# A change to a kernel

A Trainium2 kernel in Tile. Each change is traced through the code before it is run; then its result is given, and at the end why.

## The inputs

From the reference program:

~~~python
D_MODEL = 1024
BATCH = 1
SEQ = 256
DEPTH = 1
MEM_LEN = 256
D_MIX = D_MODEL
DSA_HEADS = 8
DSA_HEAD_DIM = 64
IDX_HEADS = 8
IDX_DIM = 32
TOPK_MAX = 256
Q_BLOCK = 128
GLA_HEADS = 4
GLA_DK = 64
GLA_DV = 128
GLA_GATE_RANK = 16
GLA_GATE_TEMP = 16.0
GLA_CHUNK = 64
ROPE_THETA = 500000.0
ROPE_FRACTION = 4
XATTN_HEADS = 4
XATTN_HEAD_DIM = D_MODEL // XATTN_HEADS
PEER_N_KEYS = 128
PEER_N_EXPERTS = PEER_N_KEYS * PEER_N_KEYS
PEER_HEADS = 8
PEER_D_KEY = 256
PEER_TOPK = 16
PEER_BLOCK = 128
LN_EPS = 1e-5
RMS_EPS = 1e-6
DEEPNORM_ALPHA = (2.0 * DEPTH) ** 0.25
DEEPNORM_BETA = (8.0 * DEPTH) ** -0.25
IN_SPLITS = (
    DSA_HEADS * DSA_HEAD_DIM,
    DSA_HEADS * DSA_HEAD_DIM,
    DSA_HEADS * DSA_HEAD_DIM,
    IDX_HEADS * IDX_DIM,
    IDX_DIM,
    IDX_HEADS,
    GLA_HEADS * GLA_DK,
    GLA_HEADS * GLA_DK,
    GLA_HEADS * GLA_DV,
    GLA_GATE_RANK,
    GLA_HEADS * GLA_DV,
)
IN_WIDTH = sum(IN_SPLITS)
kernel_name = "hybrid_dsa_gla_peer_deepnorm"
~~~

The reference program's inputs, by name, type and shape:

~~~text
x: float32 [1, 256, 1024]
positions: int32 [1, 256]
mem: float32 [1, 256, 1024]
w_in: float32 [1, 1024, 3384]
gla_gate_up: float32 [1, 16, 256]
gla_gate_bias: float32 [1, 256]
gla_norm_g: float32 [1, 128]
w_out: float32 [1, 1024, 1024]
ln_mix_g: float32 [1, 1024]
ln_mix_b: float32 [1, 1024]
xattn_w_q: float32 [1, 1024, 1024]
xattn_w_k: float32 [1, 1024, 1024]
xattn_w_v: float32 [1, 1024, 1024]
xattn_w_o: float32 [1, 1024, 1024]
ln_mem_g: float32 [1, 1024]
ln_mem_b: float32 [1, 1024]
peer_w_query: float32 [1, 1024, 2048]
peer_sub_keys_1: float32 [1, 128, 128]
peer_sub_keys_2: float32 [1, 128, 128]
peer_expert_down: float32 [1, 16384, 1024]
peer_expert_up: float32 [1, 16384, 1024]
ln_ffn_g: float32 [1, 1024]
ln_ffn_b: float32 [1, 1024]
~~~

## The kernel

This version passes the check below. Parts that the changes do not touch are left out, as marked.

~~~python
import itertools
import math
from contextlib import ExitStack
import numpy as np
import concourse.bacc as _bacc
import concourse.bass as bass
import concourse.tile as _tile
from concourse import mybir
from concourse._compat import with_exitstack
from concourse.bass_utils import run_bass_kernel_spmd
FT = mybir.dt.float32
FR = mybir.dt.float32r
BF = mybir.dt.bfloat16
I32 = mybir.dt.int32
U32 = mybir.dt.uint32
AF = mybir.ActivationFunctionType
OP = mybir.AluOpType
AX = mybir.AxisListType
PSUM = bass.MemoryType.PSUM
S, DM = 256, 1024
CD = 640
CH, CG = CD // 2, DM - CD
NEG = -1.0e30
GONE = -3.0e38
QP = 0
ND = 18
UGB = 4
KV = (3, 5, 7, 8, 9)
KL = 1
UM = (3, 2, 4)
ALPHA = 2.0 ** 0.25
MAGIC = 12582912.0
TWO_PI_1 = 6.28125
# ... lines 34 to 36 left out
PI_LIM = 3.1415925
@with_exitstack
def kernel_body(ctx: ExitStack, tc, I, out):
    nc = tc.nc
    vec, act, pe, gp = nc.vector, nc.scalar, nc.tensor, nc.gpsimd
    ctxA, ctxB, ctxP, ctxH = [ExitStack() for _ in range(4)]
    consts = ctx.enter_context(tc.tile_pool(name="consts", bufs=1))
    keep = ctx.enter_context(tc.tile_pool(name="keep", bufs=2))
    gath = ctx.enter_context(tc.tile_pool(name="gath", bufs=5))
    ugat = ctx.enter_context(tc.tile_pool(name="ugat", bufs=3))
    wpool = ctxA.enter_context(tc.tile_pool(name="wpool", bufs=3))
    pers = ctxA.enter_context(tc.tile_pool(name="pers", bufs=1))
    work = ctxA.enter_context(tc.tile_pool(name="work", bufs=1))
    small = ctxA.enter_context(tc.tile_pool(name="small", bufs=2))
    pmm = ctxP.enter_context(tc.tile_pool(name="pmm", bufs=4, space=PSUM))
    psm = ctxP.enter_context(tc.tile_pool(name="psm", bufs=4, space=PSUM))
    def mmt(name="mm"):
        return pmm.tile([128, 512], FT, tag="mm", name=name)
    def smt(name="sm"):
        return psm.tile([128, 512], FT, tag="sm", name=name)
    def load(pool, name, shape, dt=FT, src=None, tag=None, eng=None):
        t = pool.tile(shape, dt, name=name, tag=tag or name)
        (eng or nc.sync).dma_start(out=t, in_=I[name] if src is None else src)
        return t
    def bcast_row(ap, n):
        return bass.AP(tensor=ap.tensor, offset=ap.offset, ap=[[0, 128], [1, n]])
    def wget(nm):
        if nm in first:
            return first.pop(nm)
        src = I[nm]
        t = wpool.tile([128, 8, 256], FT, tag="w", name="w")
        nc.sync.dma_start(out=t[:, :, :src.shape[2]], in_=src)
        return t
    xT = wpool.tile([128, 8, S], FT, tag="w", name="xT")
    w0 = wpool.tile([128, 8, 256], FT, tag="w", name="w0")
# ... lines 72 to 74 left out
    first = {}
    first.update(w0a=w0, w0b=wget("w0b"))
    freq = load(pers, "freq", [128, 12])
    ident = load(consts, "ident", [128, 128])
    causn = load(pers, "causn", [128, 128])
    gup = load(pers, "gup", [16, 256])
    gbias = load(pers, "gbias", [128, 2])
    rst = load(pers, "rst", [128, 256])
    gmask = load(pers, "gmask", [128, 128], I32)
    ng = load(pers, "ng", [128, 128], src=bcast_row(I["ng"], 128))
    iot = load(consts, "iot", [128, 128])
    keysT = load(pers, "keysT", [128, 2, 128])
    kiT = pers.tile([128, S], FT, name="kiT")
    kT = pers.tile([128, 4, S], FT, name="kT")
    vD = pers.tile([128, 2, 512], FT, name="vD")
    xkT = pers.tile([128, 8, 256], FT, name="xkT")
    xv = pers.tile([128, 2, DM], FT, name="xv")
    attnz = pers.tile([128, 4, 128], FT, name="attnz")
    gp.memset(attnz, 0.0)
    state = [pers.tile([128, 2, 128], FT, name="st%d" % i) for i in range(3)]
    def rsqrt(dst, src, eps, n, small):
        a = small.tile([128, n], FT, tag="rsa%d" % n, name="rsa")
        y = small.tile([128, n], FT, tag="rsy%d" % n, name="rsy")
        t = small.tile([128, n], FT, tag="rst%d" % n, name="rst_")
        vec.tensor_scalar(a, src, float(eps), None, op0=OP.add)
        yi, ai = y.bitcast(I32), a.bitcast(I32)
        vec.tensor_scalar(yi, ai, 1, None, op0=OP.arith_shift_right)
        vec.tensor_scalar(yi, yi, -1, 0x5F3759DF, op0=OP.mult, op1=OP.add)
        for it in range(3):
            if n == 1:
                vec.scalar_tensor_tensor(t, y, a, y, op0=OP.mult, op1=OP.mult)
            else:
                vec.tensor_mul(t, y, y)
                vec.tensor_mul(t, t, a)
            vec.tensor_scalar(t, t, -0.5, 1.5, op0=OP.mult, op1=OP.add)
            vec.tensor_mul(dst if it == 2 else y, y, t)
    def norm_rows(row):
        gb = wpool.tile([128, 2, DM], FT, tag="w", name="ln")
        for i in range(2):
            nc.sync.dma_start(out=gb[:, i], in_=bcast_row(I["lnr"][row + i:row + i + 1, :], DM))
        return gb[:, 0], gb[:, 1]
    def layer_norm(r, gb, dst, small):
        st = small.tile([128, 2, 6], FT, tag="bn", name="bn")
        for i in range(2):
            vec.bn_stats(out=st[:, i], in_=r[:, i * 512:(i + 1) * 512])
        mv = small.tile([128, 2], FT, tag="mv", name="mv")
        vec.bn_aggr(out=mv, in_=st)
        rs = small.tile([128, 1], FT, tag="rs", name="rs")
        rsqrt(rs, mv[:, 1:2], 1e-5, 1, small)
        for i in range(2):
            js = slice(i * 512, (i + 1) * 512)
            vec.scalar_tensor_tensor(r[:, js], r[:, js], mv[:, 0:1], gb[0][:, js], op0=OP.subtract, op1=OP.mult)
            vec.scalar_tensor_tensor(dst[:, js], r[:, js], rs, gb[1][:, js], op0=OP.mult, op1=OP.add)
    def rotary(x, half, cs, sn, n):
        x1, x2 = x[:, :, 0:half], x[:, :, half:2 * half]
        cb = cs[:, None, :].to_broadcast([128, n, half])
        sb = sn[:, None, :].to_broadcast([128, n, half])
        t = [work.tile([128, n, half], FT, tag="ro%d%d" % (half, i), name="ro") for i in range(4)]
        vec.tensor_mul(t[0], x1, cb)
        vec.tensor_mul(t[1], x2, sb)
        vec.tensor_mul(t[2], x2, cb)
        vec.tensor_mul(t[3], x1, sb)
        vec.tensor_sub(x1, t[0], t[1])
        vec.tensor_add(x2, t[2], t[3])
    def softmax_rows(ps, scale, nh, nk, bias, p, h0, step=1):
        pv = ps[:, :nh * nk].rearrange("p (h s) -> p h s", h=nh)
        mx = small.tile([128, nh], FT, tag="mx%d" % nh, name="mx")
        nm = small.tile([128, nh], FT, tag="nm%d" % nh, name="nm")
        sm = small.tile([128, nh], FT, tag="sm%d" % nh, name="sm")
        if bias is not None:
            lm = work.tile([128, nh, nk], FT, tag="lm", name="lm")
            vec.tensor_tensor(lm, pv, bias[:, None, :nk].to_broadcast([128, nh, nk]), op=OP.add)
        else:
            lm = pv
        vec.tensor_reduce(out=mx, in_=lm, axis=AX.X, op=OP.max)
        vec.tensor_scalar(nm, mx, -scale, None, op0=OP.mult)
        for h in range(nh):
            act.activation(p[:, h0 + h * step, :nk], lm[:, h, :], AF.Exp, scale=scale, bias=nm[:, h:h + 1],
                           accum_out=sm[:, h:h + 1])
        vec.reciprocal(sm, sm)
        for h in range(nh):
            vec.tensor_scalar(p[:, h0 + h * step, :nk], p[:, h0 + h * step, :nk], sm[:, h:h + 1], None, op0=OP.mult)
    def split(src, n):
        hi = gath.tile([128, 4, n], FR, tag="gd", name="whi")
        lo = gath.tile([128, 4, n], FR, tag="gd", name="wlo")
        act.activation(hi, src, AF.Copy)
        vec.tensor_sub(lo, src, hi.bitcast(FT))
        return hi, lo
    def pair(name):
        return [wpool.tile([128, 8, S], FR, tag="sp", name=name + h, bufs=4) for h in "hl"]
    def split_to(x, cs, ts, src):
        act.activation(x[0][:, cs, ts], src, AF.Copy)
        vec.tensor_sub(x[1][:, cs, ts], src, x[0][:, cs, ts].bitcast(FT))
    def parts(a, b):
        return ((a[0], b[0]), (a[0], b[1]), (a[1], b[0]))
    def proj(xP, nms, ps):
        o = 0
        for nm in nms:
            w = wget(nm)
            n = I[nm].shape[2]
            for k in range(2):
                wp = split(w[:, 4 * k:4 * k + 4, :n], n)
                for b in range(2):
                    for c in range(4):
                        for m, (l, r) in enumerate(parts(xP, wp)):
                            pe.matmul(ps[b][:, o:o + n], lhsT=l[:, 4 * k + c, b * 128:(b + 1) * 128], rhs=r[:, c, :],
                                      start=(k == 0 and c == 0 and m == 0), stop=(k == 1 and c == 3 and m == 2))
            o += n
    def projT(nm, xP, ps):
        w = wget(nm)
        for k in range(2):
            wp = split(w[:, 4 * k:4 * k + 4, :], 256)
            products_T(wp[0], wp[1], xP, ps, k)
    def products_T(hi, lo, xP, ps, k):
        for e in range(2):
            for c in range(4):
                for m, (l, r) in enumerate(parts((hi, lo), xP)):
                    pe.matmul(ps[e][:, 0:S], lhsT=l[:, c, e * 128:(e + 1) * 128], rhs=r[:, 4 * k + c, :],
                              start=(k == 0 and c == 0 and m == 0), stop=(k == 1 and c == 3 and m == 2))
    def transpose8(src, x, b):
        for g in range(2):
            p = smt("tp")
            for i in range(4):
                c = 4 * g + i
                pe.transpose(p[:, i * 128:(i + 1) * 128], src[:, c * 128:(c + 1) * 128], ident)
            split_to(x, slice(4 * g, 4 * g + 4), TS[b], p.rearrange("p (c t) -> p c t", c=4))
    TS = [slice(0, 128), slice(128, 256)]
    B2 = range(2)
    def rr(*gens):
        gens = list(gens)
        while gens:
            for g in list(gens):
                if next(g, "end") == "end":
                    gens.remove(g)
            yield
    def two(fn):
        return rr(fn(0), fn(1))
    H2, PK = {}, {}
    V = [dict(), dict()]
    def angles(b):
        pos = load(small, "positions", [128, 1], I32, src=I["positions"][TS[b], :])
        cs = work.tile([128, 12], FT, tag="cs", name="cs", bufs=2)
        sn = work.tile([128, 12], FT, tag="sn", name="sn", bufs=2)
        pf = small.tile([128, 1], FT, tag="pf", name="pf")
        an = small.tile([128, 12], FT, tag="an", name="an")
        kk = small.tile([128, 12], FT, tag="kk", name="kk")
        vec.tensor_copy(pf, pos)
        vec.tensor_scalar(an, freq, pf, None, op0=OP.mult)
        vec.tensor_scalar(kk, an, 1.0 / (2.0 * math.pi), MAGIC, op0=OP.mult, op1=OP.add)
        vec.tensor_scalar(kk, kk, MAGIC, None, op0=OP.subtract)
        for cc in (TWO_PI_1, TWO_PI_2, TWO_PI_3):
            vec.scalar_tensor_tensor(an, kk, -cc, an, op0=OP.mult, op1=OP.add)
        vec.tensor_scalar(an, an, PI_LIM, -PI_LIM, op0=OP.min, op1=OP.max)
        act.activation(sn, an, AF.Sin)
        vec.scalar_tensor_tensor(an, an, -1.0, an, op0=OP.mult, op1=OP.max)
        vec.tensor_scalar(an, an, -1.0, math.pi / 2, op0=OP.mult, op1=OP.add)
        act.activation(cs, an, AF.Sin)
        V[b]["cs"], V[b]["sn"] = cs, sn
    def proj_in(nms, name, shape, n, bufs=2):
        ps = [mmt() for _ in B2]
        proj(xP, nms, ps)
        for b in B2:
            t = V[b][name]
            act.activation(t, ps[b][:, :n] if len(t.shape) == 2 else
                           ps[b][:, :n].rearrange("p (h d) -> p h d", d=t.shape[2]), AF.Copy)
    def index_keys(b):
        qi, ts = V[b]["qi"], TS[b]
        rotary(qi[:, :288].rearrange("p (h d) -> p h d", d=32), 4, V[b]["cs"][:, 8:12], V[b]["sn"][:, 8:12], 9)
        k4 = work.tile([128, 4, 32], FT, tag="k4", name="k4")
        vec.tensor_copy(k4, qi[:, None, 256:288].to_broadcast([128, 4, 32]))
        pt = smt("tp")
# ... lines 246 to 249 left out
        qiT = V[b]["qiT"] = work.tile([128, 2, 128], FT, tag="qiT", name="qiT", bufs=2)
        vec.tensor_copy(qiT, pt[:, 0:256].rearrange("p (a t) -> p a t", a=2))
        vec.tensor_copy(kiT[:, ts], pt[:, 256:384])
        glr = V[b]["glr"] = small.tile([16, 128], FT, tag="glr", name="glr")
        vec.tensor_copy(glr, pt[:16, 384:512])
    def index_select(b):
        ts, nk = TS[b], 128 * (b + 1)
        qiT, qi = V[b]["qiT"], V[b]["qi"]
        wi = small.tile([128, 8], FT, tag="wi", name="wi")
        vec.tensor_scalar(wi, qi[:, 288:296], 8 ** -0.5, None, op0=OP.mult)
        sc = V[b]["sc"] = work.tile([128, 256], FT, tag="sc", name="sc", bufs=2)
        for g in range(4):
# ... lines 262 to 266 left out
            rl = work.tile([128, 2, 256], FT, tag="rl", name="rl", bufs=2)
# ... lines 268 to 278 left out
        m8 = small.tile([128, 8], FT, tag="m8", name="m8")
# ... lines 280 to 288 left out
    def sparse_attention(b):
# ... lines 290 to 292 left out
        qT = work.tile([128, 4, 128], FT, tag="qT", name="qT", bufs=2)
        for i, dst in ((0, qT), (1, kT[:, :, ts])):
# ... lines 295 to 300 left out
        for gg in range(2):
            pp = work.tile([128, 4, 256], FT, tag="pp", name="pp", bufs=3)
# ... lines 303 to 311 left out
            for g in range(2):
# ... lines 313 to 317 left out
                pT = work.tile([128, 2, 2, 128], FT, tag="pT", name="pT", bufs=2)
# ... lines 319 to 328 left out
    def linear_attention(b):
        ts = TS[b]
        glr, gqk, gr, gv = V[b]["glr"], gqkT[:, :, ts], V[b]["gr"], V[b]["gv"]
# ... lines 332 to 335 left out
        gl = [work.tile([128, 4, 256], FT, tag="pp", name="gl", bufs=3) for _ in range(2)]
# ... lines 337 to 342 left out
        act.activation(za, za, AF.Exp, scale=-1.0)
        act.activation(za, za, AF.Ln, bias=1.0)
        vec.scalar_tensor_tensor(z, z, 0.0, za, op0=OP.min, op1=OP.subtract)
        bc = col(2).rearrange("p (a b c) -> p a b c", a=2, b=2)
        vec.tensor_tensor_scan(col(2), rst, col(0), 0.0, op0=OP.mult, op1=OP.add)
        bl = small.tile([128, 2, 2], FT, tag="bl", name="bl")
        vec.tensor_scalar(bl, bc[:, :, :, 63], 1.0 / 16, None, op0=OP.mult)
        dec = small.tile([128, 2, 2], FT, tag="dec", name="dec")
        act.activation(dec, bl, AF.Exp)
        e1, e2, e3 = [col(k).rearrange("p (a b c) -> p a b c", a=2, b=2) for k in (3, 4, 5)]
        act.activation(e1, bc, AF.Exp, scale=1.0 / 16)
        act.activation(e2, bc, AF.Exp, scale=-1.0 / 16)
# ... lines 355 to 359 left out
        qd = work.tile([128, 2, 128], FT, tag="qd", name="qd", bufs=2)
# ... lines 361 to 376 left out
        ket = work.tile([128, 2, 128], FT, tag="ket", name="ket")
# ... lines 378 to 415 left out
        sq = work.tile([128, 4, 128], FT, tag="rl", name="sq", bufs=2)
        ms = small.tile([128, 4], FT, tag="ms", name="ms")
# ... lines 418 to 420 left out
        rt = small.tile([128, 4], FT, tag="rr", name="rr")
        rsqrt(rt, ms, 1e-6, 4, small)
        yield
        yg = work.tile([128, 512], FT, tag="lm", name="yg")
# ... lines 425 to 427 left out
        sg = work.tile([128, 512], FT, tag="rl", name="sg", bufs=2)
        act.activation(sg, gr, AF.Exp, scale=-1.0)
        vec.tensor_scalar(sg, sg, 1.0, None, op0=OP.add)
# ... lines 431 to 433 left out
        pt = smt("tp")
# ... lines 435 to 438 left out
    def memory_keys():
# ... lines 440 to 449 left out
        for i in range(4):
# ... lines 451 to 454 left out
            yield
    def residual(xP_, nm, src, dst):
        for i in range(2):
            ps = [mmt() for _ in B2]
            proj(xP_, ["%s%d" % (nm, 2 * i), "%s%d" % (nm, 2 * i + 1)], ps)
            cs = slice(i * 512, (i + 1) * 512)
            for b in B2:
                vec.scalar_tensor_tensor(dst[b][:, cs], src[b][:, cs], ALPHA, ps[b], op0=OP.mult, op1=OP.add)
    def memory_attention(b):
        ts = TS[b]
        px = [None, None]
        for i in range(2):
            px[i] = work.tile([128, 4, 256], FT, tag="pp", name="px", bufs=3)
# ... lines 468 to 480 left out
            pT = work.tile([128, 2, 2, 128], FT, tag="pT", name="pT", bufs=2)
# ... lines 482 to 492 left out
    def pick(b, h0, n):
        ei, gt, sel = PK[b]["ei"], PK[b]["gt"], PK[b]["sel"]
        hs = slice(h0 * 16, (h0 + n) * 16)
        v = small.tile([128, n, 2, 16], FT, tag="v16", name="v16")
        ix = small.tile([128, n, 2, 16], U32, tag="i16", name="i16")
        ixf = small.tile([128, n, 2, 16], BF, tag="i16f", name="i16f")
        rows = [(S12[b, h0 + i][:, e, :], v[:, i, e, :], ix[:, i, e, :]) for i in range(n) for e in range(2)]
        yield from best16(rows, 3)
        act.copy(ixf, ix)
        cd = work.tile([128, n, 16, 16], FT, tag="lm", name="cd", bufs=1)
        for i in range(n):
            vec.tensor_tensor(cd[:, i], v[:, i, 0, :, None].to_broadcast([128, 16, 16]),
                              v[:, i, 1, None, :].to_broadcast([128, 16, 16]), op=OP.add)
        yield
        tv = small.tile([128, n, 16], FT, tag="tv", name="tv")
        tp = small.tile([128, n, 16], U32, tag="tpi", name="tpi")
        yield from best16([(cd[:, i].rearrange("p a b -> p (a b)"), tv[:, i], tp[:, i]) for i in range(n)], 2)
        ab = small.tile([128, 2, n * 16], U32, tag="ab", name="ab")
        abf = small.tile([128, 2, n * 16], BF, tag="abf", name="abf")
        tpf = tp.rearrange("p n r -> p (n r)")
        vec.tensor_scalar(ab[:, 0, :], tpf, 4, None, op0=OP.logical_shift_right)
        vec.tensor_scalar(ab[:, 1, :], tpf, 15, None, op0=OP.bitwise_and)
        act.copy(abf, ab)
        ohs = [work.tile([128, n, 16, 16], BF, tag="rl", name="oh", bufs=2) for _ in range(2)]
        for e in range(2):
            vec.tensor_tensor(ohs[e].rearrange("p n r c -> p (n r) c"),
                              abf[:, e, :, None].to_broadcast([128, n * 16, 16]),
                              iob[:, None, :].to_broadcast([128, n * 16, 16]), op=OP.is_equal)
            yield
        for e in range(2):
            for i in range(n):
                vec.tensor_tensor(ohs[e][:, i], ohs[e][:, i], ixf[:, i, e, None, :].to_broadcast([128, 16, 16]),
                                  op=OP.mult)
            yield
        for e in range(2):
            vec.tensor_reduce(out=sel[:, e, hs], in_=ohs[e].rearrange("p n r c -> p (n r) c"), axis=AX.X, op=OP.add)
            yield
        vec.scalar_tensor_tensor(ei[:, hs], sel[:, 0, hs], 128.0, sel[:, 1, hs], op0=OP.mult, op1=OP.add)
        nmx = small.tile([128, n], FT, tag="nmx", name="nmx")
        sm = small.tile([128, n], FT, tag="gsm", name="gsm")
        act.mul(nmx, tv[:, :, 0], -1.0)
        for i in range(n):
            h = h0 + i
            act.activation(gt[:, h * 16:(h + 1) * 16], tv[:, i], AF.Exp, bias=nmx[:, i:i + 1], accum_out=sm[:, i:i + 1])
        vec.reciprocal(sm, sm)
        gh = gt[:, hs].rearrange("p (n r) -> p n r", n=n)
        vec.tensor_tensor(gh, gh, sm[:, :, None].to_broadcast([128, n, 16]), op=OP.mult)
    def best16(rows, every):
        n = 0
        for k in range(2):
            ks = slice(8 * k, 8 * k + 8)
            for what in range(3 - k):
                for s, v, i in rows:
                    if what == 0:
                        vec.max(out=v[:, ks], in_=s)
                    elif what == 1:
                        vec.max_index(out=i[:, ks], in_max=v[:, ks], in_values=s)
                    else:
                        vec.match_replace(out=s, in_to_replace=v[:, ks], in_values=s, imm_value=GONE)
                    n += 1
                    if n % every == 0:
                        yield
    def picked(b):
        pt = smt("tp")
        for e in range(2):
            pe.transpose(pt[:, e * 128:(e + 1) * 128], PK[b]["sel"][:, e, :], ident)
        ixT = PK[b]["ixT"] = keep.tile([128, 128], FT, tag="ixT", name="ixT")
        nix = PK[b]["nix"] = keep.tile([128, 128], FT, tag="nix", name="nix")
        act.copy(ixT, pt[:, 0:128])
        act.mul(nix, pt[:, 128:256], -1.0)
    def take(g, n):
        for _ in range(n):
            next(g, None)
    def drain(*gens):
        for g in gens:
            for _ in g:
                pass
    xP = pair("xP")
    for k in range(2):
        split_to(xP, slice(4 * k, 4 * k + 4), slice(None), xT[:, 4 * k:4 * k + 4])
    for b in B2:
        V[b]["qi"] = work.tile([128, 312], FT, tag="qi", name="qi", bufs=2)
        V[b]["qk"] = work.tile([128, 16, 64], FT, tag="r1", name="qk", bufs=2)
        V[b]["gr"] = work.tile([128, 512], FT, tag="gr", name="gr", bufs=2)
        V[b]["gv"] = work.tile([128, 512], FT, tag="gv", name="gv", bufs=2)
        V[b]["v"] = vD[:, b, :]
        V[b]["q"], V[b]["k"] = V[b]["qk"][:, 0:8, :], V[b]["qk"][:, 8:16, :]
    proj_in(["w0a", "w0b"], "qi", None, 312)
    for b in B2:
        angles(b)
        index_keys(b)
    gqkT = work.tile([128, 4, S], FT, tag="gqk", name="gqkT")
    def proj_gqk():
        for i, nm in enumerate(("w4a", "w4b")):
            ps = [mmt(), mmt()]
            projT(nm, xP, ps)
            for e in range(2):
                act.copy(gqkT[:, 2 * i + e, :], ps[e][:, 0:S])
    sel2 = two(index_select)
    att = two(sparse_attention)
    gla = itertools.chain(linear_attention(0), linear_attention(1))
    proj_in(["w1a", "w1b"], "q", None, 512)
    take(sel2, 1)
    proj_in(["w2a", "w2b"], "k", None, 512)
    take(sel2, 1)
    proj_gqk()
    proj_in(["w3a", "w3b"], "v", None, 512)
    drain(sel2)
    xb = [load(work, "x", [128, DM], src=I["x"][TS[b], :], tag="xb%d" % b) for b in B2]
    yP = pair("yP")
    take(att, 1)
    proj_in(["w6a", "w6b"], "gv", None, 512)
    take(att, 1)
    proj_in(["w5a", "w5b"], "gr", None, 512)
    mk = memory_keys()
    for i in range(12):
        take(att, 1)
        take(gla, 1)
        take(mk, i in KV)
    drain(att, gla)
    r1 = [work.tile([128, DM], FT, tag="r1", name="r1", bufs=2) for _ in B2]
    gb = norm_rows(0)
    residual(yP, "wo", xb, r1)
    h1 = [work.tile([128, DM], FT, tag="xb%d" % b, name="h1") for b in B2]
    hP = pair("hP")
    take(mk, KL)
    for b in B2:
        layer_norm(r1[b], gb, h1[b], small)
        transpose8(h1[b], hP, b)
        take(mk, 1)
    drain(mk)
    xqT = wpool.tile([128, 8, S], FT, tag="sp", name="xqT", bufs=4)
    for i in range(4):
        ps = [mmt(), mmt()]
        projT("xq%d" % i, hP, ps)
        for e in range(2):
            act.copy(xqT[:, 2 * i + e, :], ps[e][:, 0:S])
    oP = pair("oP")
    drain(two(memory_attention))
    r2 = [work.tile([128, DM], FT, tag="r1", name="r2", bufs=2) for _ in B2]
    gb = norm_rows(2)
    residual(oP, "xo", h1, r2)
    h2P = pair("h2P")
    for b in B2:
        H2[b] = keep.tile([128, DM], FT, tag="h2", name="h2")
        layer_norm(r2[b], gb, H2[b], small)
        transpose8(H2[b], h2P, b)
    ctxP.close()
    pacc = ctx.enter_context(tc.tile_pool(name="pacc", bufs=1, space=PSUM))
    pwb = ctx.enter_context(tc.tile_pool(name="pwb", bufs=3, space=PSUM))
    ph2 = ctxH.enter_context(tc.tile_pool(name="ph2", bufs=1, space=PSUM))
    pmm = ctxP.enter_context(tc.tile_pool(name="pqm", bufs=2, space=PSUM))
    psm = pwb
    for b in B2:
        PK[b] = dict(ei=keep.tile([128, 128], I32, tag="ei", name="ei"),
                     gt=keep.tile([128, 128], FT, tag="gt", name="gt"),
                     wt=keep.tile([128, 128], FT, tag="wt", name="wt"),
                     dots=keep.tile([128, 128], FT, tag="dots", name="dots"),
                     sel=work.tile([128, 2, 128], FT, tag="qi", name="sel", bufs=2))
    S12 = {}
    s1b = [[work.tile([128, 4, 2, 128], FT, tag=t, name="s1b", bufs=n) for t, n in (("pp", 3), u)]
           for u in (("xb0", 1), ("xb1", 1))]
    def query(h):
        ps = [mmt(), mmt()]
        w = wget("pq%d" % h)
        for k in range(2):
            wp = wpool.tile([128, 2, 4, 256], FR, tag="sp", name="wp", bufs=4)
            act.activation(wp[:, 0], w[:, 4 * k:4 * k + 4], AF.Copy)
            (gp if 1 <= h <= QP else vec).tensor_sub(wp[:, 1], w[:, 4 * k:4 * k + 4], wp[:, 0].bitcast(FT))
            products_T(wp[:, 0], wp[:, 1], h2P, ps, k)
        pqT = work.tile([128, 2, S], FT, tag="gr", name="pqT", bufs=2)
        for e in range(2):
            act.copy(pqT[:, e, :], ps[e][:, 0:S])
        for b in B2:
            p = smt("ks")
            for e in range(2):
                pe.matmul(p[:, e * 128:(e + 1) * 128], lhsT=pqT[:, e, TS[b]], rhs=keysT[:, e, :],
                          start=True, stop=True)
            S12[b, h] = s1b[b][h // 4][:, h % 4]
            act.copy(S12[b, h], p[:, 0:256].rearrange("p (e n) -> p e n", e=2))
    junk = consts.tile([128, DM], BF, name="junk")
    def down(b):
        ei, dots, wt, gt = [PK[b][k] for k in ("ei", "dots", "wt", "gt")]
        hp = ph2.tile([128, DM], FT, tag="h2p", name="h2p")
        for c in range(2):
            act.copy(hp[:, c * 512:(c + 1) * 512], H2[b][:, c * 512:(c + 1) * 512])
        for k in range(128):
            g = gath.tile([128, DM], FT, tag="gd", name="gd")
            gp.indirect_dma_start(out=g, out_offset=None, in_=I["dn"],
                                  in_offset=bass.IndirectOffsetOnAxis(ap=ei[:, k:k + 1], axis=0))
            vec.tensor_tensor_reduce(out=junk, in0=g, in1=hp, scale=1.0, scalar=0.0, op0=OP.mult, op1=OP.add,
                                     accum_out=dots[:, k:k + 1])
            if k % 16 == 15:
                hs = slice(k - 15, k + 1)
                act.activation(wt[:, hs], dots[:, hs], AF.Gelu)
                vec.tensor_mul(wt[:, hs], wt[:, hs], gt[:, hs])
            yield
    def up_row(b, k, pool):
        g = pool.tile([128, CG], FT, tag="gu", name="gu")
        gp.indirect_dma_start(out=g, out_offset=None, in_=I["upg"],
                              in_offset=bass.IndirectOffsetOnAxis(ap=PK[b]["ei"][:, k:k + 1], axis=0))
        return g
    yg0 = pacc.tile([128, CG], FT, name="yg0")
    def up_rows_pe(b):
        for k in range(128):
            g = up_row(b, k, ugat)
            d = ugat.tile([128, 128], FT, tag="dg", name="dg")
            act.activation(d, ident, AF.Copy, scale=PK[b]["wt"][:, k:k + 1])
            pe.matmul(yg0, lhsT=d, rhs=g, start=(k == 0), stop=(k == 127))
            yield
    gd0, gd1, gu0 = down(0), down(1), up_rows_pe(0)
    iob = small.tile([128, 16], BF, tag="iob", name="iob", bufs=1)
    act.copy(iob, iot[:, 0:16])
    query(0)
    query(1)
    drain(pick(0, 0, 2))
    query(2)
    query(3)
    for i in range(1, 8):
        if i < 3:
            query(2 * i + 2)
            query(2 * i + 3)
        for j, _ in enumerate(pick(i // 4, 2 * (i % 4), 2)):
            take(gd0, j < ND)
            take(gu0, i > 1 and j % UM[0] < UM[1])
        if i == 3:
            picked(0)
    picked(1)
    drain(gd0)
    ctxP.close()
    ctxA.close()
    big = ctxB.enter_context(tc.tile_pool(name="big", bufs=1))
    ust = ctxB.enter_context(tc.tile_pool(name="ust", bufs=2))
    ugb = ctxB.enter_context(tc.tile_pool(name="ugb", bufs=UGB))
    sml = ctxB.enter_context(tc.tile_pool(name="sml", bufs=3))
    W = big.tile([128, 128, S], FT, name="W")
    yg1 = big.tile([128, CG], FT, name="yg1")
    def second_keys(b, g):
        nix = PK[b]["nix"]
        o = W[:, :, b * 128 + 4 * g:b * 128 + 4 * g + 4]
        for j in range(4):
            t = 4 * g + j
            act.activation(o[:, :, j], iot, AF.Abs, bias=nix[:, t:t + 1])
        act.activation(o, o, AF.Relu, scale=-1.0, bias=1.0)
    def weights(b):
        ixT = PK[b]["ixT"]
        pt = smt("tr")
        pe.transpose(pt[:, 0:128], PK[b]["wt"], ident)
        wT = sml.tile([128, 128], FT, tag="wT", name="wT", bufs=1)
        vec.tensor_copy(wT, pt[:, 0:128])
        yield
        for t0 in range(0, 128, 4):
            p = smt("wb")
            if b == 0:
                second_keys(0, t0 // 4)
            for j in range(4):
                t = t0 + j
                a = sml.tile([128, 128], FT, tag="oa", name="oa", bufs=6)
                vec.tensor_scalar(a, iot, ixT[:, t:t + 1], wT[:, t:t + 1], op0=OP.is_equal, op1=OP.mult)
                pe.matmul(p[:, j * 128:(j + 1) * 128], lhsT=W[:, :, b * 128 + t], rhs=a, start=True, stop=True)
            act.activation(W[:, :, b * 128 + t0:b * 128 + t0 + 4], p.rearrange("p (j i) -> p i j", j=4), AF.Copy)
            yield
    def up_rows_dve(b):
        wt = PK[b]["wt"]
        for k in range(128):
            g = up_row(b, k, ugb)
            if k == 0:
                vec.tensor_scalar(yg1, g, wt[:, 0:1], None, op0=OP.mult)
            else:
                vec.scalar_tensor_tensor(yg1, g, wt[:, k:k + 1], yg1, op0=OP.mult, op1=OP.add)
            yield
    gw = weights(0)
    take(gw, 1)
    for k, _ in enumerate(gd1):
        take(gu0, k % UM[2] == 0)
        if k % 4 == 0:
            take(gw, 1)
            second_keys(1, k // 4)
    drain(gw)
    for _ in weights(1):
        take(gu0, 1)
    drain(gu0)
    ctxH.close()
    pyy = ctxB.enter_context(tc.tile_pool(name="pyy", bufs=1, space=PSUM))
    py = [[pyy.tile([128, CH], FT, name="py%d%d" % (b, i)) for i in B2] for b in B2]
    def up_dense():
        for q in range(64):
            wh = ust.tile([128, 2, S], FR, tag="wh", name="wh")
            wl = ust.tile([128, 2, S], FR, tag="wl", name="wl")
            ws = W[:, 2 * q:2 * q + 2, :]
            act.activation(wh, ws, AF.Copy)
            vec.tensor_sub(wl, ws, wh.bitcast(FT))
            for e in range(2):
                u = gath.tile([128, DM], FT, tag="gd", name="u")[:, :CD]
                uh = ust.tile([128, CD], FR, tag="uh", name="uh", bufs=3)
                ul = ust.tile([128, CD], FR, tag="ul", name="ul", bufs=3)
                nc.sync.dma_start(out=u, in_=I["upd"][2 * q + e])
                act.activation(uh, u, AF.Copy)
                vec.tensor_sub(ul, u, uh.bitcast(FT))
                for b in range(2):
                    for i, (l, r) in enumerate(((wh, uh), (wh, ul), (wl, uh))):
                        for c in range(2):
                            pe.matmul(py[b][c], lhsT=l[:, e, TS[b]], rhs=r[:, c * CH:(c + 1) * CH],
                                      start=(q == 0 and e == 0 and i == 0), stop=(q == 63 and e == 1 and i == 2))
            yield
    gr = up_rows_dve(1)
    for _ in up_dense():
        take(gr, 2)
    gb = [gath.tile([128, DM], FT, tag="gd", name="ln") for _ in B2]
    for i in B2:
        nc.scalar.dma_start(out=gb[i], in_=bcast_row(I["lnr"][4 + i:5 + i, :], DM))
    for b in range(2):
        r3 = gath.tile([128, DM], FT, tag="gd", name="r3")
        h2 = H2[b]
        for c in range(2):
            cs = slice(c * CH, (c + 1) * CH)
            vec.scalar_tensor_tensor(r3[:, cs], h2[:, cs], ALPHA, py[b][c], op0=OP.mult, op1=OP.add)
        vec.scalar_tensor_tensor(r3[:, CD:], h2[:, CD:], ALPHA, (yg0, yg1)[b], op0=OP.mult, op1=OP.add)
        layer_norm(r3, gb, r3, sml)
        for i in range(2):
            js = slice(i * 512, (i + 1) * 512)
            nc.sync.dma_start(out=out[b * 128:(b + 1) * 128, js], in_=r3[:, js])
    ctxB.close()
def _chunk(w, cols):
    return np.ascontiguousarray(w[:, cols].reshape(8, 128, -1).transpose(1, 0, 2))
def _consts():
    r = np.arange(128)
    c = {}
    c["ident"] = np.eye(128, dtype=np.float32)
    c["causn"] = np.where(r[None, :] <= r[:, None], 0.0, NEG).astype(np.float32)
    c["gmask"] = ((r[:, None] <= r[None, :]) & (r[:, None] // 64 == r[None, :] // 64)).astype(np.int32)
# ... lines 824 to 828 left out
    c["rst"] = rst
    c["iot"] = np.ascontiguousarray(np.broadcast_to(np.arange(128, dtype=np.float32), (128, 128)))
    return c
def kernel(x, positions, mem, w_in, gla_gate_up, gla_gate_bias, gla_norm_g, w_out,
# ... lines 833 to 835 left out
    A = lambda a: np.ascontiguousarray(np.asarray(a))
    win = A(w_in)[0]
    R = lambda a, b: np.arange(a, b)
    a = dict(_consts())
    a["x"] = A(x)[0]
    a["xT"] = _chunk(a["x"].T, slice(None))
    a["positions"] = A(positions).reshape(S, 1)
    a["memT"] = _chunk(A(mem)[0].T, slice(None))
    a["w0a"] = _chunk(win, R(1536, 1792))
    a["w0b"] = _chunk(win, np.concatenate([R(1792, 1832), R(2856, 2872)]))
# ... lines 846 to 855 left out
    a["ng"] = A(gla_norm_g)
    a["keysT"] = A(np.stack([A(peer_sub_keys_1)[0].T, A(peer_sub_keys_2)[0].T], axis=1))
    a["dn"] = A(peer_expert_down)[0]
    up = A(peer_expert_up)[0]
    a["upd"] = A(up[:, :CD].reshape(128, 128, CD))
    a["upg"] = A(up[:, CD:])
    a["lnr"] = np.concatenate([A(v) for v in (ln_mix_g, ln_mix_b, ln_mem_g, ln_mem_b, ln_ffn_g, ln_ffn_b)])
    nc = _bacc.Bacc("TRN2", target_bir_lowering=False, num_devices=1)
    I = {n: nc.dram_tensor(n, v.shape, mybir.dt.from_np(v.dtype), kind="ExternalInput").ap() for n, v in a.items()}
    out = nc.dram_tensor("out_0_dram", (S, DM), FT, kind="ExternalOutput").ap()
    with _tile.TileContext(nc) as tc:
        kernel_body(tc, I, out)
    r = run_bass_kernel_spmd(nc, [a], core_ids=[0])
    return np.asarray(r.results[0]["out_0_dram"]).reshape(1, S, DM)
~~~

## The check

Each version is built for the chip and then run in the instruction-level simulator with its race detector on. The run must end, and the outputs must be finite and agree with the reference within bounds. A version can fail by a data race, a semaphore race, a deadlock, NaN or inf, wrong values, a read of memory that it has not written, or a refusal by the build. The simulator fills memory that was never written with NaN and refuses most reads of bytes that still belong to an earlier tile. Tile gives a tile its slot at its first write; tiles of one tag take their slots in the order in which the code first writes them, while other ready work may be reordered; a deadlock over slots is found when the kernel is built.

## Change 1, to the kernel above

~~~diff
--- before.py
+++ after.py
@@ -24,10 +24,11 @@
 GONE = -3.0e38
 QP = 0
 ND = 18
-UGB = 4
+LAG = 1
+UGB = 2
 KV = (3, 5, 7, 8, 9)
 KL = 1
-UM = (3, 2, 4)
+UM = (1,1,5)
 ALPHA = 2.0 ** 0.25
 MAGIC = 12582912.0
 TWO_PI_1 = 6.28125
@@ -191,13 +192,16 @@
                 for m, (l, r) in enumerate(parts((hi, lo), xP)):
                     pe.matmul(ps[e][:, 0:S], lhsT=l[:, c, e * 128:(e + 1) * 128], rhs=r[:, 4 * k + c, :],
                               start=(k == 0 and c == 0 and m == 0), stop=(k == 1 and c == 3 and m == 2))
-    def transpose8(src, x, b):
+    def transpose8(src, x, b, full=None):
         for g in range(2):
             p = smt("tp")
             for i in range(4):
                 c = 4 * g + i
                 pe.transpose(p[:, i * 128:(i + 1) * 128], src[:, c * 128:(c + 1) * 128], ident)
-            split_to(x, slice(4 * g, 4 * g + 4), TS[b], p.rearrange("p (c t) -> p c t", c=4))
+            pv = p.rearrange("p (c t) -> p c t", c=4)
+            if full is not None:
+                act.copy(full[:, 4 * g:4 * g + 4, :], pv)
+            split_to(x, slice(4 * g, 4 * g + 4), TS[b], pv)
     TS = [slice(0, 128), slice(128, 256)]
     B2 = range(2)
     def rr(*gens):
@@ -633,10 +637,13 @@
     gb = norm_rows(2)
     residual(oP, "xo", h1, r2)
     h2P = pair("h2P")
+    h2T = [None, None]
+    wq0 = wget("pq0")
     for b in B2:
         H2[b] = keep.tile([128, DM], FT, tag="h2", name="h2")
         layer_norm(r2[b], gb, H2[b], small)
-        transpose8(H2[b], h2P, b)
+        h2T[b] = work.tile([128, 8, 128], FT, tag=("gqk", "pp")[b], name="h2T", bufs=(1, 3)[b])
+        transpose8(H2[b], h2P, b, h2T[b])
     ctxP.close()
     pacc = ctx.enter_context(tc.tile_pool(name="pacc", bufs=1, space=PSUM))
     pwb = ctx.enter_context(tc.tile_pool(name="pwb", bufs=3, space=PSUM))
@@ -652,6 +659,21 @@
     S12 = {}
     s1b = [[work.tile([128, 4, 2, 128], FT, tag=t, name="s1b", bufs=n) for t, n in (("pp", 3), u)]
            for u in (("xb0", 1), ("xb1", 1))]
+    def query0(b):
+        ps = smt("q0")
+        for e in range(2):
+            for c in range(8):
+                pe.matmul(ps[:, e * 128:(e + 1) * 128], lhsT=wq0[:, c, e * 128:(e + 1) * 128], rhs=h2T[b][:, c, :],
+                          start=(c == 0), stop=(c == 7))
+        pqT = work.tile([128, 2, 128], FT, tag="gr", name="pqT", bufs=2)
+        act.copy(pqT, ps[:, 0:256].rearrange("p (e t) -> p e t", e=2))
+        key_products(b, 0, pqT)
+    def key_products(b, h, pqT):
+        p = smt("ks")
+        for e in range(2):
+            pe.matmul(p[:, e * 128:(e + 1) * 128], lhsT=pqT[:, e, :], rhs=keysT[:, e, :], start=True, stop=True)
+        S12[b, h] = s1b[b][h // 4][:, h % 4]
+        act.copy(S12[b, h], p[:, 0:256].rearrange("p (e n) -> p e n", e=2))
     def query(h):
         ps = [mmt(), mmt()]
         w = wget("pq%d" % h)
@@ -664,12 +686,7 @@
         for e in range(2):
             act.copy(pqT[:, e, :], ps[e][:, 0:S])
         for b in B2:
-            p = smt("ks")
-            for e in range(2):
-                pe.matmul(p[:, e * 128:(e + 1) * 128], lhsT=pqT[:, e, TS[b]], rhs=keysT[:, e, :],
-                          start=True, stop=True)
-            S12[b, h] = s1b[b][h // 4][:, h % 4]
-            act.copy(S12[b, h], p[:, 0:256].rearrange("p (e n) -> p e n", e=2))
+            key_products(b, h, pqT[:, :, TS[b]])
     junk = consts.tile([128, DM], BF, name="junk")
     def down(b):
         ei, dots, wt, gt = [PK[b][k] for k in ("ei", "dots", "wt", "gt")]
@@ -694,25 +711,29 @@
         return g
     yg0 = pacc.tile([128, CG], FT, name="yg0")
     def up_rows_pe(b):
-        for k in range(128):
-            g = up_row(b, k, ugat)
-            d = ugat.tile([128, 128], FT, tag="dg", name="dg")
-            act.activation(d, ident, AF.Copy, scale=PK[b]["wt"][:, k:k + 1])
-            pe.matmul(yg0, lhsT=d, rhs=g, start=(k == 0), stop=(k == 127))
+        rows = []
+        for k in range(128 + LAG):
+            if k < 128:
+                rows.append(up_row(b, k, ugat))
+            if k >= LAG:
+                j = k - LAG
+                d = ugat.tile([128, 128], FT, tag="dg", name="dg")
+                act.activation(d, ident, AF.Copy, scale=PK[b]["wt"][:, j:j + 1])
+                pe.matmul(yg0, lhsT=d, rhs=rows[j], start=(j == 0), stop=(j == 127))
             yield
     gd0, gd1, gu0 = down(0), down(1), up_rows_pe(0)
     iob = small.tile([128, 16], BF, tag="iob", name="iob", bufs=1)
     act.copy(iob, iot[:, 0:16])
-    query(0)
-    query(1)
-    drain(pick(0, 0, 2))
-    query(2)
-    query(3)
-    for i in range(1, 8):
-        if i < 3:
-            query(2 * i + 2)
-            query(2 * i + 3)
-        for j, _ in enumerate(pick(i // 4, 2 * (i % 4), 2)):
+    query0(0)
+    drain(pick(0, 0, 1))
+    query0(1)
+    todo = ((0, 1, 2), (0, 3, 2), (0, 5, 2), (0, 7, 1), (1, 0, 2), (1, 2, 2), (1, 4, 2), (1, 6, 2))
+    nq = 1
+    for i, (b, h, n) in enumerate(todo):
+        for nq in range(nq, min(8, 2 * i + 4)):
+            query(nq)
+        nq = min(8, 2 * i + 4)
+        for j, _ in enumerate(pick(b, h, n)):
             take(gd0, j < ND)
             take(gu0, i > 1 and j % UM[0] < UM[1])
         if i == 3:
@@ -740,18 +761,24 @@
         pe.transpose(pt[:, 0:128], PK[b]["wt"], ident)
         wT = sml.tile([128, 128], FT, tag="wT", name="wT", bufs=1)
         vec.tensor_copy(wT, pt[:, 0:128])
-        yield
-        for t0 in range(0, 128, 4):
-            p = smt("wb")
-            if b == 0:
-                second_keys(0, t0 // 4)
-            for j in range(4):
-                t = t0 + j
-                a = sml.tile([128, 128], FT, tag="oa", name="oa", bufs=6)
-                vec.tensor_scalar(a, iot, ixT[:, t:t + 1], wT[:, t:t + 1], op0=OP.is_equal, op1=OP.mult)
-                pe.matmul(p[:, j * 128:(j + 1) * 128], lhsT=W[:, :, b * 128 + t], rhs=a, start=True, stop=True)
-            act.activation(W[:, :, b * 128 + t0:b * 128 + t0 + 4], p.rearrange("p (j i) -> p i j", j=4), AF.Copy)
-            yield
+        if b == 0:
+            for g in range(2):
+                second_keys(0, g)
+        ps = {}
+        for g in range(33):
+            if b == 0 and g < 30:
+                second_keys(0, g + 2)
+            if g < 32:
+                ps[g] = smt("wb")
+                for j in range(4):
+                    t = 4 * g + j
+                    a = sml.tile([128, 128], FT, tag="oa", name="oa", bufs=4)
+                    vec.tensor_scalar(a, iot, ixT[:, t:t + 1], wT[:, t:t + 1], op0=OP.is_equal, op1=OP.mult)
+                    pe.matmul(ps[g][:, j * 128:(j + 1) * 128], lhsT=W[:, :, b * 128 + t], rhs=a, start=True, stop=True)
+                    yield
+            if g:
+                t0 = b * 128 + 4 * (g - 1)
+                act.activation(W[:, :, t0:t0 + 4], ps[g - 1].rearrange("p (j i) -> p i j", j=4), AF.Copy)
     def up_rows_dve(b):
         wt = PK[b]["wt"]
         for k in range(128):
@@ -762,15 +789,14 @@
                 vec.scalar_tensor_tensor(yg1, g, wt[:, k:k + 1], yg1, op0=OP.mult, op1=OP.add)
             yield
     gw = weights(0)
-    take(gw, 1)
     for k, _ in enumerate(gd1):
         take(gu0, k % UM[2] == 0)
-        if k % 4 == 0:
-            take(gw, 1)
+        take(gw, 1)
+        if k % 4 == 2:
             second_keys(1, k // 4)
     drain(gw)
-    for _ in weights(1):
-        take(gu0, 1)
+    for k, _ in enumerate(weights(1)):
+        pass
     drain(gu0)
     ctxH.close()
     pyy = ctxB.enter_context(tc.tile_pool(name="pyy", bufs=1, space=PSUM))
@@ -784,8 +810,8 @@
             vec.tensor_sub(wl, ws, wh.bitcast(FT))
             for e in range(2):
                 u = gath.tile([128, DM], FT, tag="gd", name="u")[:, :CD]
-                uh = ust.tile([128, CD], FR, tag="uh", name="uh", bufs=3)
-                ul = ust.tile([128, CD], FR, tag="ul", name="ul", bufs=3)
+                uh = ust.tile([128, CD], FR, tag="uh", name="uh", bufs=2)
+                ul = ust.tile([128, CD], FR, tag="ul", name="ul", bufs=2)
                 nc.sync.dma_start(out=u, in_=I["upd"][2 * q + e])
                 act.activation(uh, u, AF.Copy)
                 vec.tensor_sub(ul, u, uh.bitcast(FT))
@@ -863,7 +889,7 @@
     nc = _bacc.Bacc("TRN2", target_bir_lowering=False, num_devices=1)
     I = {n: nc.dram_tensor(n, v.shape, mybir.dt.from_np(v.dtype), kind="ExternalInput").ap() for n, v in a.items()}
     out = nc.dram_tensor("out_0_dram", (S, DM), FT, kind="ExternalOutput").ap()
-    with _tile.TileContext(nc) as tc:
+    with _tile.TileContext(nc, ) as tc:
         kernel_body(tc, I, out)
     r = run_bass_kernel_spmd(nc, [a], core_ids=[0])
     return np.asarray(r.results[0]["out_0_dram"]).reshape(1, S, DM)
~~~

### Trace

1. The hunks in order.
 - Constants: `LAG = 1`, `UGB` 4 to 2, `UM=(1,1,5)`. `ND = 18` stays.
 - `transpose8` gains `full`, an extra ScalarE copy out of the "sm" PSUM tile.
 - `wq0` is taken early from wpool tag "w". `h2T` takes work tags "gqk" and "pp".
 - `query0(b)` and `key_products` are new: head 0 in plain fp32 per block, in "sm" banks.
 - `up_rows_pe` runs its matmul one row behind its gather.
 - The driver is redone: head 0 alone is picked first, then the `todo` list.
 - `weights` is skewed by one group with a yield per token, "oa" 6 to 4. The `gd1` loop, `weights(1)`, "uh"/"ul" bufs 3 to 2 and `TileContext(nc, )` follow.

2. `transpose8` and `h2T`. Tag "gqk" was `[128, 4, 256]` fp32, 4096 bytes per partition; `h2T[0]` is `[128, 8, 128]`, also 4096. `gqkT` has no later use in the printed lines. Tag "pp" has 3 slots: `h2T[1]`, `s1b[0][0]`, `s1b[1][0]`, which is exactly three. Each half writes `full[:, 4g:4g+4, :]` for g = 0 and 1, so all 8 chunks exist before `query0`. The copy is ScalarE reading PSUM, which is legal.

3. Does `wq0` block tag "w"? The 3 slots hold `gb` from `norm_rows(2)`, the xo weights in turn, then `wq0`. No `wget` stands between `wq0` and `query0(1)`, its last reader. `query(1)` comes later. No cycle.

4. `query0`. For e = 0 and 1 in one bank, eight matmuls each, start at c = 0, stop at c = 7; group e=0 is finished before e=1 opens. By the Trainium skill's PSUM page a start clears bits over the bank and not data, so columns 0..127 stay intact. Operands are SBUF fp32 on both sides. `key_products` receives `pqT` of 128 tokens, and `query` passes `pqT[:, :, TS[b]]`. The shapes match.

5. The `nq` loop. i=0: range(1,4) gives queries 1, 2, 3, then nq=4. i=1: 4, 5. i=2: 6, 7, then nq=8. From i=3 on the range is empty. Heads needed: i=0 heads 1, 2; i=1 heads 3, 4; i=2 heads 5, 6; i=3 head 7. All `S12` entries exist in time, and block 1 head 0 comes from `query0(1)`.

6. Are the `ei` columns that `down(0)` reads written first? `down` reads `ei[:, k:k + 1]` at trip k. `pick` writes `ei[:, hs]` only after its last yield. Before the `todo` loop, `drain(pick(0, 0, 1))` writes hs = 0..15, so 16 columns exist.

7. Count the yields of `pick(0, 1, 2)`. First `best16`: 4 rows; k=0 gives 3*4 = 12 steps, k=1 gives 2*4 = 8, total 20, every=3, so 6 yields. One yield follows `cd`. Second `best16`: 2 rows, 6+4 = 10 steps, every=2, so 5 yields. Then is_equal 2, mult 2, reduce 2. Total 6+1+5+6 = 18, so j runs 0..17. With `take(gd0, j < ND)` and ND = 18, every j takes one row.

8. Hand run of i=0. j=0 runs the `hp` copies and the gather k=0. j=15 gathers k=15 and does the Gelu over 0..15, whose `gt` columns are written. j=16 emits the gather with `ei[:, 16:17]`. j=17 emits the one with `ei[:, 17:18]`. The `scalar_tensor_tensor` that writes `ei[:, 16:48]` is emitted when the generator resumes after j=17, that is, after both gathers.

9. Could an earlier writer cover columns 16 and 17? `ei` comes from keep, tag "ei"; the printed writer is only that `pick` line, and the sole prior call had h0=0, n=1. The pool is open from the start and its "ei" slots have had no other tile. In the old code `drain(pick(0, 0, 2))` gave 32 columns before 18 rows were taken, so the 18 was safe there. Tile derives dependencies from code order, so the later write becomes a write-after-read and must wait for the gathers. No schedule supplies the values in time.

10. Later trips. Available columns against rows taken by the end: i=1, 48 against 36; i=2, 80 against 54; i=3 (n=1: 3+1+2+6 = 12 yields), 112 against 66. Only i=0 is short, by two columns.

11. `gu0`. It starts at i=2 with 18 rows; `down` has 36 rows done, so `wt` 0..31 exist. By the end of i=3 gu0 has 30 trips against 66 down rows; i=7 starts at 84 against 120, `wt` good to 111, needed up to 100. With LAG 1 two "gu" tiles are live of 3 slots. k=128 only does the matmul of j=127. Sound.

12. `weights`. g=0 has keys 0 and 1 up front and 2 added; g=29 adds 31. The PSUM tiles `ps[g]` and `ps[g-1]` need 2 of 3 slots. The evacuation of group g-1 writes columns already read by its matmuls. There are 128 yields; `gd1` has 128 trips and `drain(gw)` runs the tail. `second_keys(1, k // 4)` at k=2..126 covers groups 0..31. "uh", "ul", "oa" with fewer bufs have no tile held beyond its own matmuls.

13. The left-out lines decide nothing here. The one fault found is certain on every schedule: at i=0 the indirect DMAs for k=16 and k=17 take row indices from bytes of `ei` that nothing has written. It should be met as a read of unwritten memory, ahead of any garbage index or wrong value that follows from it.

Verdict before the run: it reads memory that it has not written, or goes out of bounds (chance of passing: 3 in 100).

### Result

The version read memory that it had not written, or went out of bounds.

~~~text
RuntimeError: Attempt to read data for sbuf tensor ei_3208 (id: 400) accessed memory that's uninitialized
~~~

## Trying a fix

Step 8 of the trace found this: `ei_3208` is block 0's `ei`, uninitialized in columns 16 and 17 when `down(0)` gathers at j=16 and j=17. The first pick supplies 16 columns, so `ND` must be at most 16; (id: 400) only identifies the tensor.

~~~diff
--- before.py
+++ after.py
@@ -24,5 +24,5 @@
 GONE = -3.0e38
 QP = 0
-ND = 18
+ND = 16
 LAG = 1
 UGB = 2
~~~

The first todo entry now gathers rows 0 to 15, exactly the columns written. Later totals are 32, 48 and 60 rows against 48, 80 and 112 columns, then all 128 are available. The slower `down(0)` must still lead `gu0`: the fifth entry starts with wt 0..47 and uses at most 46; the eighth needs 100 and has 111. No tile or slot count changes. A hidden value or race fault elsewhere in the large change remains the main risk. Chance of passing: 90 in 100.

The patched version passed the check.

The pass confirms that 16 first-entry gathers stay within the 16 written columns; the patched version was not run on a chip. This cures the fault. "`ND` must be at most 16" is too strong: capping only the first entry would also do. "has 111" holds only from the eighth entry's fourth trip; it starts with 95. The global limit gives up some interleaving, leaving `down(0)` four rows for `drain(gd0)`.

## Why change 1 failed

The deciding rule is in the code: a column must be written in program order before its gather, because Tile orders accesses by code order. The checker reports the breach. Before the change the same `take(gd0, j < ND)` was protected by `drain(pick(0, 0, 2))`.

A chip would be harmed (not run): leftover SBUF bytes would serve as expert row indices, giving wrong rows or possibly an invalid address, which the Trainium skill's hang page lists as a cause of DMA aborts.

The trace in hindsight. Steps 7 and 8 decided it, and step 9 ruled out an earlier writer. The recounts in steps 7 and 10 hold. Step 11 describes the failing version: there `wt` up to 111 is ready when i=7 starts. The patched version starts i=7 with 108 rows and `wt` up to 95, and reaches 111 at j=3, before `gu0` needs 96 at j=13. Step 2 relied on printed lines only for the end of `gqkT`. The patched version keeps `h2T`, `query0`, the `todo` list, the `nq` loop and the skewed `weights`, so its pass supports steps 2 to 5 and 12 in the simulator only.

To carry over. When a producer's first batch is made smaller and a consumer is interleaved with a generator by a fixed trip count, count the yields before the producer's write. Then compare the rows taken with the columns already written at every trip, up to the last one before that write.
